# A change to a kernel

A Trainium2 kernel in Tile. Each change is traced through the code before it is run; then its result is given, and at the end why.

## The inputs

From the reference program:

~~~python
D_MODEL = 1024
BATCH = 1
SEQ = 1024
DEPTH = 1
CHUNK = 64
N_LEFT_CHUNKS = 8
HEAD_DIM = 64
N_HEADS_A = 8
N_HEADS_B = 8
WIDTH_A = N_HEADS_A * HEAD_DIM
WIDTH_B = N_HEADS_B * HEAD_DIM
MIX_WIDTH = WIDTH_A + WIDTH_B
MAX_REL = 128
Q_BLOCK = 128
D_FF = 2816
CONV_WIDTH = 3
EPS = 1e-6
NEG_INF = -1e30
kernel_name = "hybrid_chunked_stickbreaking_convffn"
_drawn_inputs = setup_inputs
def setup_inputs(seed: int = 0) -> dict:
    key = jax.random.key(seed)
    ks = jax.random.split(key, 16)
    f32 = jnp.float32
    x = jax.random.normal(ks[0], (BATCH, SEQ, D_MODEL), f32)
    norm1_g = 1.0 + 0.02 * jax.random.normal(ks[1], (DEPTH, D_MODEL), f32)
    w_in = jax.random.normal(ks[2], (DEPTH, D_MODEL, 3 * MIX_WIDTH), f32) * D_MODEL ** -0.5
    rel_bias = 0.1 * jax.random.normal(ks[3], (DEPTH, N_HEADS_A, 2 * MAX_REL + 1), f32)
    norm_a_g = 1.0 + 0.02 * jax.random.normal(ks[4], (DEPTH, WIDTH_A), f32)
    norm_b_g = 1.0 + 0.02 * jax.random.normal(ks[5], (DEPTH, WIDTH_B), f32)
    w_out = jax.random.normal(ks[6], (DEPTH, MIX_WIDTH, D_MODEL), f32) * MIX_WIDTH ** -0.5
    norm2_g = 1.0 + 0.02 * jax.random.normal(ks[7], (DEPTH, D_MODEL), f32)
    w_ffn_in = jax.random.normal(ks[8], (DEPTH, D_MODEL, 2 * D_FF), f32) * D_MODEL ** -0.5
    conv_w = jax.random.normal(ks[9], (DEPTH, CONV_WIDTH, 2 * D_FF), f32) * CONV_WIDTH ** -0.5
    conv_b = 0.01 * jax.random.normal(ks[10], (DEPTH, 2 * D_FF), f32)
    w_ffn_out = jax.random.normal(ks[11], (DEPTH, D_FF, D_MODEL), f32) * D_FF ** -0.5
    final_g = 1.0 + 0.02 * jax.random.normal(ks[12], (D_MODEL,), f32)
    return {"x": x, "norm1_g": norm1_g, "w_in": w_in, "rel_bias": rel_bias,
            "norm_a_g": norm_a_g, "norm_b_g": norm_b_g, "w_out": w_out,
            "norm2_g": norm2_g, "w_ffn_in": w_ffn_in, "conv_w": conv_w,
            "conv_b": conv_b, "w_ffn_out": w_ffn_out, "final_g": final_g}
def setup_inputs(seed=0):
    import zlib
    import numpy as np
    out = dict(_drawn_inputs(seed))
    spreads = {}
    factors = {'norm_a_g': 5.319, 'norm_b_g': 5.129, 'norm2_g': 5.023, 'conv_b': 8.0, 'final_g': 2.887}
    for name, (base, spread) in spreads.items():
        noise = np.random.default_rng([zlib.crc32(name.encode()), seed]).standard_normal(out[name].shape)
        drawn = base * np.exp(spread * noise) if base else spread * noise
        out[name] = __import__('jax').numpy.asarray(drawn.astype(out[name].dtype))
    for name, factor in factors.items():
        out[name] = (out[name] * factor).astype(out[name].dtype)
    return out
~~~

## The kernel

This version passes the check below. Parts that the changes do not touch are left out, as marked.

~~~python
from collections import deque
from contextlib import ExitStack, contextmanager
import concourse.bass as bass
import concourse.tile as tile
from concourse import mybir
from concourse._compat import with_exitstack
from concourse.masks import make_identity, make_lower_triangular
F32 = mybir.dt.float32
F32R = mybir.dt.float32r
BF16 = mybir.dt.bfloat16
AF = mybir.ActivationFunctionType
ALU = mybir.AluOpType
AX = mybir.AxisListType
P = 128
T = 1024
D = 1024
KT = 8
G = 2
GW = 512
# ... lines 20 to 24 left out
RING = 7
POOL_I = (0, 3, 6)
T_SLOTS = {
    "t2": ("s0", "s1", "s2", "s3"), "t3": ("s11", "s6", "h1", "l1"), "t4": ("h2", "l2", "x4", "x5"),
}
# ... lines 30 to 36 stand in the diff
BEHIND_V = {"V": 1.0, "S": 5.0, "D": 7.0}
RATE_B, LEAD_B = 10.0, 4.0
RATES_A, LEAD_A = (11.0, 13.0, 13.0, 13.0), 6.5
LAG = 0.25
START = 8.0
SLACK = 0.6
# ... lines 43 to 46 left out
ROW_STEP = 7
PATIENCE = 12
WARM = 10
TAIL_A = (6, 8, 4)
# ... lines 51 to 57 stand in the diff
@with_exitstack
def tile_hybrid_block(
    ctx: ExitStack,
    tc: tile.TileContext,
    xT: bass.AP,
    x_rows: bass.AP,
    consts: bass.AP,
# ... lines 65 to 70 left out
    outT: bass.AP,
):
    nc = tc.nc
    V, S, PE, GP = nc.vector, nc.scalar, nc.tensor, nc.gpsimd
    cp = ctx.enter_context(tc.tile_pool(name="cp", bufs=1))
    wp = ctx.enter_context(tc.tile_pool(name="wp", bufs=2))
    ps = ctx.enter_context(tc.tile_pool(name="ps", bufs=2, space=bass.MemoryType.PSUM))
    dp = ctx.enter_context(tc.tile_pool(name="dp", bufs=1, space=bass.MemoryType.DRAM))
    pools = {}
    @contextmanager
    def stage(name):
        with tc.tile_pool(
            name=f"{name}p", bufs=2, space=bass.MemoryType.PSUM, reuse_waits="tile"
        ) as pools["psum"]:
            with tc.tile_pool(name=f"{name}s", bufs=2, reuse_waits="tile") as pools["sbuf"]:
                yield
    def big(name):
        return pools["psum"].tile([P, 2 * GW], F32, tag="big", name=name)
    def zbank(name):
        return pools["psum"].tile([P, GW], F32, tag="z", name=name, bufs=4)
    def med(name):
        return ps.tile([P, GW], F32, tag="med", name=name)
    def pj(name):
# ... lines 94 to 103 stand in the diff
    GP.memset(ones, 1.0)
    eps = one("eps", "eps", shape=(P, 1))
    GP.memset(eps, EPS)
    def sub(out, a, b, eng=None):
        (eng or V).tensor_tensor(out=out, in0=a, in1=r32(b), op=ALU.subtract)
# ... lines 109 to 113 left out
            raw = wp.tile([P, D], F32, tag="wr", name=f"{name}_r", bufs=1)
# ... lines 115 to 120 left out
    def rows(g):
        return slice(g * GW, (g + 1) * GW)
    def mm3(outs, wh, wl, sl, mh, ml, first, last, groups=(0, 1)):
        for i, (w, t) in enumerate(((wh, mh), (wh, ml), (wl, mh))):
            for o, g in zip(outs, groups):
                PE.matmul(
                    o, w[:, sl], t[:, rows(g)],
                    start=first and i == 0, stop=last and i == 2,
                )
    def cols(k):
        return slice(k * P, (k + 1) * P)
    def root(r, sums, width):
        S.activation(r, sums, AF.Sqrt, bias=eps, scale=1.0 / width)
        V.reciprocal(r, r)
    def totals(sums, nc_, name):
        o = med(f"{name}_ms")
        for n, s in enumerate(sums):
            for c in range(nc_):
                PE.matmul(
                    o[:, 2 * c : 2 * c + 2], s[:, cols(c)], ones,
                    start=n == 0 and c == 0, stop=n == len(sums) - 1, skip_group_check=True,
                )
        return o[:, : 2 * nc_].rearrange("p (c u) -> p c u", u=2)[:, :, 0]
    def rstd(sums, c0, c1, width, rn, name):
        root(rn[:, c0:c1], totals(sums, c1 - c0, name), width)
    def across(ob, rn, c0, c1):
        for c in range(c0, c1):
            PE.transpose(ob[:, cols(c - c0)], rn[:, c : c + 1].to_broadcast([P, P]), ident)
    def spread(rn, c0, c1, rb, name):
        ob = med(f"{name}_rb")[:, : (c1 - c0) * P]
        across(ob, rn, c0, c1)
        S.copy(rb, ob)
# ... lines 153 to 157 left out
    rn3 = one("rn3", "rn3", shape=(P, 8))
    with tc.tile_pool(name="kp", bufs=2) as kp:
        def work(tag, name, dt=F32):
            return pools["sbuf"].tile([P, 2 * GW], dt, tag=tag, name=name)
        def half_work(tag, name, dt=F32, bufs=4):
            return pools["sbuf"].tile([P, GW], dt, tag=tag, name=name, bufs=bufs)
        def slot(k, name, dt=F32):
            return one(f"x{k}", name, dt, pool=cp if k < 8 else kp) if k < 8 else kp.tile(
# ... lines 166 to 196 left out
        def all_v():
# ... lines 198 to 202 left out
            def own(tag, dt=F32R, shape=(P, T)):
                return pools["sbuf"].tile(list(shape), dt, tag=tag, name=f"v_{tag}", bufs=1)
# ... lines 205 to 216 left out
            t2_low = area(wp.tile([P, D], F32R, tag="wr", name="t2l", bufs=1)) + [
                kp.tile([P, GW], F32R, tag="eb", name=f"t2l{i}") for i in range(2)
            ]
            t4_low = []
            row = area(kp.tile([P, D], F32, tag="rb", name="row", bufs=1))
# ... lines 222 to 460 left out
        class Flow:
            def __init__(self):
                self.now, self.free, self.chains = 0.0, dict.fromkeys("VSGDL", 0.0), []
            def add(self, *ops, after=(), behind=None, slack=0.0):
                c = Chain(ops, self.now + LAG + slack, after, behind, slack)
                self.chains.append(c)
                return c
            def start(self, c):
                if c.behind and not c.behind.begun or not all(a.done for a in c.after):
                    return None
                ready = max([c.t] + [a.t for a in c.after])
# ... lines 472 to 496 left out
            def emit(self, *chains):
                for c in chains:
                    while not c.done:
                        if not self.step():
                            raise RuntimeError("a chain waits for what never comes")
            def need(self, *chains):
                self.emit(*chains)
                self.now = max([self.now] + [c.t for c in chains])
# ... lines 505 to 507 left out
        def on_v(n, do, own="V"):
            return own, n / 960 + 0.075, 0.09, do
        def on_s(n, do):
            return "S", n / 1200 + 0.1, 0.1, do
# ... lines 512 to 515 left out
        class Ring:
            def __init__(self, n):
                self.users, self.last = deque([None] * n), None
            def chain(self, *ops, after=(), then=(), slack=SLACK):
# ... lines 520 to 593 left out
                        t = pools["sbuf"].tile([P, T], F32R, tag=tag, name=f"{what}_{self.n}", bufs=1)
# ... lines 595 to 597 left out
                        l = pools["sbuf"].tile([P, GW], F32R, tag="c", name=f"{what}l_{self.n}", bufs=1)
# ... lines 599 to 607 left out
        flow, raw_chains = Flow(), {}
# ... lines 609 to 661 left out
        A, B = slice(0, 64), slice(64, 128)
# ... lines 663 to 701 left out
        def project_qk(n):
            for what in ("q", "k") if n > 4 else ("k",):
# ... lines 704 to 709 left out
                for i, (g, k) in enumerate(steps):
# ... lines 711 to 722 left out
                    last = count[g] == KT
# ... lines 724 to 750 left out
        HS = (A, B)
        class BlockB:
# ... lines 753 to 792 left out
                    self.at[h] = pools["sbuf"].tile(
                        [P, T + P], F32, tag="pt", name=f"t{self.nm}_{h}"
                    )
# ... lines 796 to 805 left out
            def output(self, yy):
# ... lines 807 to 809 left out
                for j in range(nk):
                    for h in range(2):
                        off = (i + j) * P + h * 64
# ... lines 813 to 830 left out
        class BlockA:
            def __init__(self, p, i):
                self.p, self.i, self.n = p, i, p + 4
                self.nk = min(KT - i, 5)
                self.cost = self.nk / 30
                self.pr, self.chain, self.turned = [None] * 2, [None] * 2, []
            def scores(self, h):
# ... lines 838 to 840 left out
                bias, qs, nm = bias_of[p][0], cols(i), f"a{p}_{i}_{h}"
                s, mine = bigs.get(f"s{nm}")
# ... lines 843 to 847 left out
                elif nk == 1:
# ... lines 849 to 854 left out
                for o, k0, kw in regions:
                    PE.matmul(o, q[:, qs], k[:, k0 : k0 + kw], start=True, stop=False)
                    PE.matmul(o, q[:, qs], l[:, k0 : k0 + kw], start=False, stop=True)
                    flow.work(kw / 1200 + 0.03)
                bb = bias[:, h, :] if nk > 1 else bias[:, h, :P]
                if not h:
                    self.st = kp.tile([P, 6], F32, tag="st", name=f"st{nm}", bufs=4)
                st = self.st
                pr = pools["sbuf"].tile([P, 5 * P], F32, tag="ws", name=f"p{nm}", bufs=3)
# ... lines 864 to 871 left out
                def top():
                    V.tensor_reduce(
                        out=st[:, h : h + 1], in_=full, axis=AX.XY if nk == 5 else AX.X, op=ALU.max,
# ... lines 875 to 877 left out
                self.chain[h] = flow.add(
                    on_v(2 * P + 100 * (nk == 5), mask),
                    on_v(w, top),
                    on_s(w + 170, lambda: S.activation(
                        po, full, AF.Exp, bias=st[:, h : h + 1], accum_out=st[:, 2 + h : 3 + h]
                    )),
# ... lines 884 to 891 stand in the diff
                nk, nm = self.nk, f"a{self.p}_{self.i}"
                m = min(nk, 4)
                ready(self.chain[h])
                odd = self.i % 2
                if not h and not odd:
                    pts[self.p] = pools["sbuf"].tile([P, 2, 10, P], F32, tag="pt", name=f"pt{nm}", bufs=1)
                pt = self.pt = pts[self.p]
                turns = [(f"{h}", pt[:, h, 3 * odd : 3 * odd + 2 * m - 1 : 2, :], [(h, b) for b in range(m)])]
                if h and nk == 5:
                    turns.append(("2", pt[:, :, 1 if odd else 8, :], [(b, 4) for b in range(2)]))
                for name, o, parts in turns:
                    tp, mine = meds.get(f"tp{nm}_{name}")
                    for b, (src, c) in enumerate(parts):
                        PE.transpose(tp[:, cols(b)], self.pr[src][:, cols(c)], ident)
                    flow.work(0.109 * len(parts))
                    w = len(parts)
                    tp = tp[:, : w * P].rearrange("p (b c) -> p b c", c=P)
                    mine.append(flow.add(on_s(w * P, lambda o=o, tp=tp: S.copy(o, tp))))
# ... lines 910 to 920 stand in the diff
                ready(*self.turned, *mate.turned)
                parts = [(i + u, pt[:, :, 2 * u : 2 * u + 2, :], slice(0, 2 * P)) for u in range(1, min(mate.nk, 4) + 1)]
                parts.append((i, pt[:, :, 0, :], slice(0, P)))
                if mate.nk == 5:
                    parts.append((i + 5, pt[:, :, 1, :], slice(P, 2 * P)))
                for j, (c, t, q) in enumerate(parts):
                    for h in range(2):
                        PE.matmul(
                            yy[HS[h], q], v[:, c * P + h * 64 : c * P + (h + 1) * 64], t[:, h],
                            start=j == 0, stop=j == len(parts) - 1, skip_group_check=True,
# ... lines 931 to 937 stand in the diff
            for c in range(4):
                PE.matmul(
                    o[:, 2 * c : 2 * c + 2], sums[:, cols(c)], ones,
                    start=c == 0, stop=True, skip_group_check=True,
                )
            flow.work(0.9)
            o = o[:, :8].rearrange("p (c u) -> p c u", u=2)[:, :, 0]
            if extra:
                op = on_v(4, lambda: V.tensor_tensor(out=out, in0=out, in1=o, op=ALU.add))
            else:
                op = on_v(4, lambda: V.tensor_copy(out, o))
            mine.append(flow.add(op, after=extra))
            return mine[0]
        def flow_root(r, after):
            return flow.add(
                on_s(1300, lambda: S.activation(r, r, AF.Sqrt, bias=eps, scale=1.0 / 512)),
                on_v(8, lambda: V.reciprocal(r, r)),
                after=after,
            )
        def flow_spread(rn, g, rb, name):
            ob, mine = meds.get(f"{name}_rb")
            across(ob, rn, 4 * g, 4 * g + 4)
            flow.work(0.44)
            mine.append(flow.add(on_s(GW, lambda: S.copy(rb, ob))))
            return mine[0]
        def prepare_b(g):
            r = rows(g)
            for i in range(4, 8):
                if g == 0:
                    yh[i], yl[i] = hpair(i, "y")
                def begin(i=i):
                    for t, x in zip(spill[i - 4], (yh[i], yl[i])):
                        nc.sync.dma_start(r32(x[:, r]), t[:, r])
                yb_chains[i, g] = flow.add(load(512, begin), after=[spilled[i - 4]])
        def out_part(wh, wl, base, d, g, name):
            o, mine = pjs.get(f"{name}_{d}_{g}")
            for k in range(base, base + 4):
# ... lines 975 to 979 left out
                if c:
                    flow.need(c)
                off = (k - base) * 256 + (d % 2) * P
                mm3([o], wh, wl, slice(off, off + P), yh[k], yl[k], k == base, k == base + 3, (g,))
# ... lines 984 to 986 left out
            x = x2[d][:, rows(g)]
            rb, rb_chains = rb_of[base]
# ... lines 989 to 1012 left out
        rb1 = kp.tile([P, T], F32, tag="rb", name="rb1", bufs=1)
        at = {"qk": -1, "av": -1}
        zs, bs = Banks(zbank, flow.need, 4), Banks(med, flow.need)
        eb_last = [None, None]
        def product(o, own, left, what, start=True):
# ... lines 1018 to 1028 left out
        def out_in_place(n, what, t, r, after):
            x = {}
            def scale():
# ... lines 1032 to 1046 left out
        def copy_chain(do, after=()):
# ... lines 1048 to 1050 left out
        def early(n):
            own = ahead[n]
# ... lines 1053 to 1115 left out
        def first_query():
            own = ahead[0]
# ... lines 1118 to 1123 left out
            for g in range(G):
                o, mine = zs.get(f"q4_{g}")
                for k in range(KT):
                    mm3([o], lead["h"], lead["l"], cols(k), hh[k], hl[k], k == 0, k == KT - 1, (g,))
                    flow.work(0.68)
                    if (g, k) == (0, 3):
                        for i in range(2):
                            ob, his = zs.get(f"rb1_ob{i}")
# ... lines 1132 to 1163 left out
        def ready(*chains):
            for c in chains:
                while not c.done or c.t > flow.now + 0.3:
                    us = next(fill, None)
                    if us is None:
                        break
                    done[0] += us
            flow.need(*chains)
        def need(n):
            advance()
            while n not in qk_chains:
                c = next(fill)
                if c is not None:
                    done[0] += c
                advance()
            if n not in v_of:
                raise RuntimeError("v was not asked for")
# ... lines 1181 to 1187 left out
        def finish_b(n, y):
            gain, parts = c1(C_GY + 4 + n), []
# ... lines 1190 to 1211 left out
        with stage("b"):
            b_acts = [pools["sbuf"].tile([P, T], F32, tag=f"b{i}", name=f"acts{i}", bufs=1) for i in range(3)]
            first = pools["sbuf"].tile([P, T], BF16, tag="first", name="first", bufs=1)
# ... lines 1215 to 1222 left out
            for b in range(len(items) + 3):
                cur, h = items[b] if b < len(items) else (None, 0)
                step = (RATE_B / 16 if cur else DRAIN) / (1.5 if b < 2 else 3)
                if cur:
                    n = cur.n
                    if n not in yb_of:
                        need(n)
                        ready(*qk_chains[n])
                        yb_of[n] = kp.tile([P, T], F32, tag=f"y{(0, 1, 2, 1)[n]}", name=f"y{n}", bufs=1)
                        at["qk"] = n - 1
                    cur.scores(h)
# ... lines 1234 to 1238 left out
                if ending:
                    pair, ending = ending, []
                    n = pair[0].n
                    if pair[0].i == ORDER_B[0]:
                        ready(*v_chains[n])
                    yy, mine = meds.get(f"y{pair[0].nm}")
                    i0, i1 = sorted(o.i for o in pair)
                    for o in pair:
                        o.output(yy[:, cols(o.i == i1)])
                    def copy(y=yb_of[n], yy=yy, i0=i0, i1=i1):
                        S.copy(
                            y.rearrange("p (c t) -> p c t", t=P)[:, i0 : i1 + 1 : i1 - i0, :],
                            yy[:, : 2 * P].rearrange("p (c t) -> p c t", t=P),
                        )
                    mine.append(flow.add(on_s(2 * P, copy)))
                    y_chains.setdefault(n, []).append(mine[0])
                    if pair[-1].i == ORDER_B[-1]:
# ... lines 1256 to 1258 left out
                        finish_b(n, yb_of[n])
# ... lines 1260 to 1267 left out
        a_stage = stage("a")
        a_stage.__enter__()
        blocks = [BlockA(p, i) for p in range(4) for i in range(KT)]
# ... lines 1271 to 1279 stand in the diff
            def copy():
                if i % 4 == 1:
                    yq_of[p] = kp.tile([P, GW], F32, tag="sq", name=f"yq{p}_{i}", bufs=1)
                V.tensor_tensor(
                    out=yq_of[p][:, (i % 4 - 1) * P : (i % 4 + 1) * P], in0=yy[:, : 2 * P],
                    in1=x["t"][:, : 2 * P], op=ALU.mult,
                )
# ... lines 1287 to 1290 left out
            c = fs.chain(on_s(2 * P, spread), on_v(2 * P, copy), then=yq_chains, slack=0.0)[1]
            mine.append(c)
            yq_chains[0] = c
            if i % 4 == 1:
                return
            if i == 3:
                yh[p] = kp.tile([P, T], F32R, tag=f"y{p}", name=f"yh{p}", bufs=1)
                if p < 2:
                    yl[p] = work("wq", f"yl{p}", F32R)
                else:
                    yl[p] = kp.tile([P, T], F32R, tag="v", name=f"yl{p}", bufs=4)
                if p == 0:
                    sq_of[0] = kp.tile([P, T], F32, tag="y3", name="sq_a", bufs=1)
            gain, yhr, ylr, sq = c1(C_GY + p), yh[p][:, r], yl[p][:, r], sq_of[0][:, r]
            def low():
                V.scalar_tensor_tensor(
                    out=ylr, in0=yq_of[p], scalar=gain, in1=r32(yhr), op0=ALU.mult, op1=ALU.subtract
                )
            ops = [
                on_s(GW, lambda: S.activation(yhr, yq_of[p], AF.Copy, scale=gain)),
# ... lines 1311 to 1317 stand in the diff
        for b in range(len(blocks) + 2):
            cur = blocks[b] if b < len(blocks) else None
            turning = blocks[b - 1] if 0 <= b - 1 < len(blocks) else None
            ending = blocks[b - 2] if 0 <= b - 2 < len(blocks) else None
            step = (cur.cost * RATES_A[cur.p] if cur else DRAIN) / 4
            if b == len(blocks):
                at["qk"] = 7
            if cur and cur.i == 0:
                n, p = cur.n, cur.p
                at["qk"] = n - 1
                need(n)
                ready(*qk_chains[n])
            advance()
            if cur and cur.i == 4 and cur.p < 3:
                need(cur.n + 1)
            if b in (2, 3):
                g = b - 2
                rn_chains["b", g] = flow_totals(yb_of[0][:, rows(g)], f"nb_{g}", rn2[:, 4 * g : 4 * g + 4])
                if g == 1:
                    rn_chains["b"] = flow_root(rn2, [rn_chains["b", g] for g in range(G)])
            if cur and cur.p == 0 and cur.i in (3, 6):
                load_v(cur.i // 3 + 5)
            if cur and cur.i == 2:
                if cur.p < 3:
                    load_bias(cur.p + 1)
                if cur.p == 1:
                    flow.need(rn_chains["b"])
                    rbb = kp.tile([P, T], F32, tag="v", name="rbb", bufs=4)
# ... lines 1346 to 1355 stand in the diff
                if ending and h == 0 and ending.i % 2:
                    if ending.i == 1:
                        ready(*v_chains[ending.n])
# ... lines 1359 to 1361 left out
                    for j in range(2):
                        blocks[b - 3 + j].spread(yy[:, cols(2 + j)])
# ... lines 1364 to 1371 left out
        for _ in range(TAIL_A[0]):
# ... lines 1373 to 1376 left out
        for _ in w_missed:
# ... lines 1378 to 1381 left out
        done_a = flow_root(rn3, [rn_chains["a", g] for g in range(G)])
        rba = kp.tile([P, T], F32, tag="rb", name="rba", bufs=1)
        for _ in range(TAIL_A[1]):
            next(fill, None)
        flow.need(done_a)
        rba_chains = []
        rb_of[0] = rba, rba_chains
        for g in range(G):
            for _ in range(TAIL_A[2]):
                next(fill, None)
            rba_chains.append(flow_spread(rn3, g, rba[:, rows(g)], f"na_{g}"))
        for _ in fill:
# ... lines 1394 to 1397 left out
        def norm_part(d, r, accs, pool, name):
            x2_part(x2, d, r, accs, pool, name)
        def x2_part(x2, d, r, accs, pool, name, sq=None):
            own = KT - len(accs)
            if d == 0 or d > own:
                S.activation(accs[max(d - own, 0)], x2[d][:, r], AF.Square)
            else:
                if sq is None:
                    sq = pool.tile([P, GW], F32, tag="sq", name=f"{name}_sq{d}", bufs=1)
                sq = sq[:, : r.stop - r.start]
                S.activation(sq, x2[d][:, r], AF.Square)
# ... lines 1409 to 1415 stand in the diff
            rstd(accs[g], 4 * g, 4 * g + 4, D, rn1, f"n2_{g}")
            yield
            ob = med(f"n2_{g}_rb")
            across(ob, rn1, 4 * g, 4 * g + 4)
            low = []
            for i, k in enumerate(K_ORDER[g]):
                if g == 0:
                    hp2[k] = hpair(k, "h2", H2_TAGS.get(k))
                f, (h, l) = x2[k][:, r], (t[:, r] for t in hp2[k])
                V.scalar_tensor_tensor(
                    out=f, in0=f, scalar=c1(C_G2 + k), in1=ob, op0=ALU.mult, op1=ALU.mult
# ... lines 1427 to 1431 left out
                if i == KT - 1:
# ... lines 1433 to 1438 left out
            S.copy(up_w[ct][0], up_r[ct])
        def first_low(ct):
            sub(up_w[ct][1], up_r[ct], up_w[ct][0])
# ... lines 1442 to 1448 stand in the diff
                    for ct in (0, NF):
                        nc.sync.dma_start(up_r[ct], w_up[ct])
                if g == 0 and d % 2 == 0:
# ... lines 1452 to 1459 left out
                if first is not None:
                    first_high(first)
                nc.sync.dma_start(x2_d[d][:, rows(g)], x2[d][:, rows(g)])
# ... lines 1463 to 1473 stand in the diff
        def minus(out, a, b, eng):
            eng.tensor_tensor(out=out, in0=a, in1=b, op=ALU.subtract)
        def plus(out, a, b, eng):
            eng.tensor_tensor(out=out, in0=a, in1=b, op=ALU.add)
        def piece(src, name, eng=None):
            h, l = [fp.tile([P, GW], F32R, tag=t, name=f"{name}{t}", bufs=RING) for t in ("ph", "pl")]
# ... lines 1480 to 1489 left out
        class Left:
# ... lines 1491 to 1505 left out
            def make(self, what, eng=None):
# ... lines 1507 to 1509 left out
                elif what == "s2":
                    minus(g[:, lo], v[:, lo], g[:, lo], eng or V)
                elif what == "s4":
# ... lines 1513 to 1515 left out
            def high(self, what):
                h, l = [
                    fp.tile([P, GW], F32R, tag=t, name=f"u{what}_{self.f}{t}", bufs=RING)
# ... lines 1519 to 1537 left out
        def combine_all(what):
            low = None
            for k in range(4 if what == "t4" else 0):
                minus(x2[k + 4][:, lo], x2[k + 4][:, lo], x2[k + 4][:, hi], V)
# ... lines 1542 to 1557 left out
        def product(o, f, left, what, start=True):
            wh, wl = up_p[f].pop(left)
            for k in range(4):
                bh, bl = right(what, k)
                for i, (w, t) in enumerate(((wh, bh), (wh, bl), (wl, bh))):
                    PE.matmul(
                        o, w[:, cols(k)], t, start=start and k == 0 and i == 0,
                        stop=k == 3 and i == 2, skip_group_check=True,
                    )
        class Finish:
# ... lines 1568 to 1571 left out
            def first(self, w):
# ... lines 1573 to 1575 left out
                S.activation(t, self.c[w], AF.Identity, bias=c1(C_CB + ct), scale=c1(C_W2 + ct))
            def taps(self, w):
                ct, o, t = self.ct(w), self.c[w], self.t[w]
                for lag, c in ((1, C_W1), (2, C_W0)):
                    V.scalar_tensor_tensor(
                        out=t[:, : T - lag], in0=o[:, lag:], scalar=c1(c + ct),
                        in1=t[:, : T - lag], op0=ALU.mult, op1=ALU.add,
# ... lines 1583 to 1585 left out
            def gate(self):
                V.tensor_tensor(out=self.t["v"], in0=self.t["v"], in1=self.t["g"], op=ALU.mult)
                nc.sync.dma_start(act_d[self.f], self.t["v"])
        def up_first():
            o = {(g, ct): zbank(f"u{ct}_{g}") for g in range(G) for ct in (0, NF)}
            c = {f: (at("s7", f"cg{f}"), at("s8", f"cv{f}")) for f in (0,)}
# ... lines 1592 to 1597 stand in the diff
                w1[n] += [piece(raws[n][:, r], f"up1_{n}{i}") for i, r in enumerate(halves)]
            def plain(o, w, k, g, first, last, r=None):
                wh, wl = w
                for i, (a, t) in enumerate(((wh, 0), (wh, 1), (wl, 0))):
                    PE.matmul(
                        o, a[:, cols(k if r is None else r)], hp2[k][t][:, rows(g)],
                        start=first and i == 0, stop=last and i == 2,
                    )
# ... lines 1606 to 1612 stand in the diff
                        next(norms[1])
                    plain(o[0, ct], up_w[ct], k, 0, k == 0, k == KT - 1)
                    n += 1
                S.copy(c[0][ct // NF][:, lo], o[0, ct])
# ... lines 1617 to 1622 left out
            for i, k in enumerate(K_ORDER[1]):
                for ct in (0, NF):
                    plain(o[1, ct], up_w[ct], k, 1, i == 0, i == KT - 1)
# ... lines 1626 to 1641 left out
            def product_1(n, bank):
                os = [bank(f"u1_{n}{g}") for g in range(G)]
                for k in range(KT):
                    for g in range(G):
                        plain(os[g], w1[n][k // 4], k, g, k == 0, k == KT - 1, k % 4)
                return lambda: [S.copy(c[1][n][:, rows(g)], os[g]) for g in range(G)]
# ... lines 1648 to 1800 left out
        def prepare_down(entry):
# ... lines 1802 to 1804 left out
            a, b, nm = None, None, f"{p}_{i}"
# ... lines 1806 to 1853 left out
        ready = iter([(i, p) for _, i, p in entries])
        steps = {}
        def step_down():
            e = next(ready, None)
# ... lines 1858 to 1868 left out
        waiting = []
        def freed(i, p):
# ... lines 1871 to 1877 left out
            elif i == 5 and p in (5, 6):
# ... lines 1879 to 1890 left out
        def last_down(chunk, x2):
            accs = [
                at(where[1 + i // 2, 2 + i % 2], f"n3_acc{i}") for i in range(4)
            ]
            res = [
                at(where[7, i], f"res{i}").rearrange("p (d t) -> p d t", d=4) for i in range(2)
            ]
            sqs = [at(where[8, i], f"n3_sq{i}") for i in range(2)]
            def final(c0, c_end):
# ... lines 1900 to 1925 stand in the diff
                        todo.pop(0)
            todo = []
            for c0, c_end in LAST:
                sl = slice(c0 * P, c_end * P)
                for d in range(KT):
                    o = (med if d % 2 else pj)(f"dnl_{d}_{c0}")[:, : (c_end - c0) * P]
                    for n, f in enumerate(chunk):
                        (wh, wl), (xh, xl) = last_w[f], last_x[f]
                        for i, (w, t) in enumerate(((wh, xh), (wh, xl), (wl, xh))):
                            PE.matmul(
# ... lines 1936 to 1945 stand in the diff
                    elif d in (2, 3, 4):
                        go(1)
                todo.append(final(c0, c_end))
# ... lines 1949 to 1959 stand in the diff
                load_up(f + 2)
            left = Left(f + 1) if f + 1 < NF else None
            if left:
                def after(n):
                    pass
            else:
                for n, slot in enumerate(("wr", "h0", "s4", "s5")):
                    load_down(0, n, slot)
                def after(n):
# ... lines 1969 to 1976 left out
                    if n == 3:
                        for p, slot in zip(range(1, 5), ("x6", "x7", "x0", "x1")):
                            load_down(p, 2, slot)
                        for p, slot in zip(range(1, 5), ("x2", "x3", "h3", "l3")):
# ... lines 1981 to 1985 left out
        for d, slot in enumerate(("h4", "l4", "h5", "l5", "h6", "l6", "h7", "l7")):
# ... lines 1987 to 1989 left out
        for n, (c, i, p) in enumerate(entries):
            ps_ = CHUNKS[c]
            if p == ps_[0]:
                if i == 2:
                    bank[c, i] = bank[c, 0]
                elif i in (3, 6):
# ... lines 1996 to 2008 left out
            for m in range(4):
                for j, (w, t) in enumerate(((wh, xh), (wh, xl), (wl, xh))):
                    PE.matmul(
                        o[m], w[:, cols(m)], t,
                        start=i in (0, 1, 4, 5) and p == ps_[0] and j == 0,
                        stop=p == ps_[-1] and j == 2, skip_group_check=True,
# ... lines 2015 to 2030 left out
        with tc.manual_schedule(engines={V.engine, GP.engine}):
            last_down([2 * NP, 2 * NP + 1], x2n)
    pe_order.__exit__(None, None, None)
def _layout(inputs):
    import numpy as np
    def a(name):
        return np.asarray(inputs[name])
    def cols(v):
        return v.reshape(-1, P).T
    def tiles(w):
        k, n = w.shape
        return w.reshape(k // P, P, n // P, P).transpose(2, 1, 0, 3).reshape(n // P, P, k)
    w_in = a("w_in")[0]
    w_v = np.concatenate([w_in[:, 2560:3072], w_in[:, 1024:1536]], axis=1)
    w_out = a("w_out")[0].reshape(2, 4, P, 4, 2 * P)[::-1].transpose(0, 3, 2, 1, 4).reshape(8, P, D)
    w_v = w_v.reshape(8, P, D)
    rel = a("rel_bias")[0]
    idx = np.clip(np.arange(2 * P)[None, :] - np.arange(P)[:, None], -P, P) + P
    conv_w = a("conv_w")[0]
# ... lines 2050 to 2057 stand in the diff
    )
    return {
        "xT": a("x")[0, ::-1].T.reshape(KT, P, T),
        "x_rows": a("x")[0, ::-1].reshape(KT, P, D),
        "consts": consts,
        "toep": rel[:, idx].transpose(1, 0, 2),
# ... lines 2064 to 2069 left out
def kernel(**inputs):
# ... lines 2071 to 2075 left out
    for name, v in _layout(inputs).items():
        v = _np.ascontiguousarray(v)
        arrays[f"in_{name}_dram"] = v
        args.append(
            nc.dram_tensor(f"in_{name}_dram", v.shape, mybir.dt.from_np(v.dtype), kind="ExternalInput").ap()
        )
    out = nc.dram_tensor("out_0_dram", (KT, P, T), F32, kind="ExternalOutput").ap()
# ... lines 2083 to 2086 left out
~~~

## The check

Each version is built for the chip and then run in the instruction-level simulator with its race detector on. The run must end, and the outputs must be finite and agree with the reference within bounds. A version can fail by a data race, a semaphore race, a deadlock, NaN or inf, wrong values, a read of memory that it has not written, or a refusal by the build. The simulator fills memory that was never written with NaN and refuses most reads of bytes that still belong to an earlier tile. Tile gives a tile its slot at its first write; tiles of one tag take their slots in the order in which the code first writes them, while other ready work may be reordered; a deadlock over slots is found when the kernel is built. The race detector takes semaphore waits and drains, with what follows from them, as order. Queue order serves between TensorE's matmuls and transposes, except in the row-tile case below; on another engine it does not order a compute instruction's write after an earlier compute instruction's read, whatever the distance. It also counts as data races, when nothing orders them, two engines on one PSUM bank and 32-partition quadrant, reads included; two matmuls from different row tiles of one tiling mode into one bank and quadrant; and two Pool instructions in which different Q7 cores both read or both write the same 16 partitions, the cores being counted from each operand's start partition. A wait on an engine's compute instruction covers its earlier compute instructions. Most reads of SBUF or PSUM bytes last written under another tensor's name are refused, padding included.

## Change 1, to the kernel above

~~~diff
--- before.py
+++ after.py
@@ -30,7 +30,8 @@
 CHUNKS = (range(5), range(5, 10))
 LAST = ((0, 3), (3, 6), (6, 8))
 ORDER_B = (7, 0, 6, 1, 5, 2, 4, 3)
-POOL_D = {3: (2,), 6: (6, 7), 8: (2, 4)}
+POOL_D = {3: (2,), 6: (6, 7)}
+ENDS = ((0, 0), (4, 0), (2, 1), (6, 0))
 BACK, BACK_STEP = 1.0, 0.6
 BEHIND_V = {"V": 1.0, "S": 5.0, "D": 7.0}
 BACK, BACK_STEP = 1.0, 0.6
@@ -51,7 +52,7 @@
 X2_TAGS = ("h1", "l1", "h2", "l2", "x4", "x5", "h0", "l0")
 LATE_W = ("wo6", "wo7")
 H2_TAGS = {0: ("x6", "x7"), 1: ("x0", "x1"), 2: ("x2", "x3")}
-C_G1, C_G2, C_GY, C_GF, C_W0, C_W1, C_W2, C_CB, C_TB = 0, 8, 16, 24, 32, 76, 120, 164, 208
+C_G1, C_G2, C_GY, C_GF, C_TB, C_W0, C_W1, C_W2, C_CB = 0, 8, 16, 24, 32, 40, 84, 128, 172
 C_N = 216
 def r32(ap):
     return ap.bitcast(F32)
@@ -94,10 +95,12 @@
         return ps.tile([P, GW], F32, tag="pj", name=name)
     def one(tag, name, dt=F32, shape=(P, T), pool=cp):
         return pool.tile(list(shape), dt, tag=tag, name=name)
-    cst = one("cst", "cst", shape=(P, C_N))
-    nc.scalar.dma_start(cst, consts[:, :C_N])
+    cst = one("cst", "cst", shape=(P, C_W0))
+    nc.scalar.dma_start(cst, consts[:, :C_W0])
+    conv = {}
     def c1(off):
-        return cst[:, off : off + 1]
+        t, off = (cst, off) if off < C_W0 else (conv["t"], off - C_W0)
+        return t[:, off : off + 1]
     ident = one("ident", "ident", shape=(P, P))
     make_identity(nc, ident)
     ones = one("ones", "ones", shape=(P, 2))
@@ -884,8 +887,15 @@
                     after=[bias_of[p][1]],
                 )
                 if h:
+                    odd = i % 2
+                    if not odd:
+                        shares[p] = pools["sbuf"].tile([P, 2, 2, 64], F32, tag="sh", name=f"sh{nm}", bufs=1)
+                    self.share = shares[p][:, odd]
+                    def widen(o=self.share):
+                        S.copy(o, st[:, 4:6].rearrange("p (h c) -> p h c", c=1).to_broadcast([P, 2, 64]))
                     self.scale = flow.add(
-                        on_v(8, lambda: V.reciprocal(st[:, 4:6], st[:, 2:4])), after=self.chain
+                        on_v(8, lambda: V.reciprocal(st[:, 4:6], st[:, 2:4])), on_s(P, widen),
+                        after=self.chain,
                     )
                 mine.append(self.chain[h])
             def turn(self, h):
@@ -910,11 +920,7 @@
                     self.turned += mine
             def spread(self, rr):
                 flow.need(self.scale)
-                for h in range(2):
-                    PE.matmul(
-                        rr[HS[h], :], self.st[:, 4 + h : 5 + h].to_broadcast([P, 64]), ident,
-                        start=True, stop=True, skip_group_check=True,
-                    )
+                PE.transpose(rr, self.share.rearrange("p h c -> p (h c)"), ident)
                 flow.work(0.11)
             def output(self, yy, mate):
                 i, v, pt = self.i, v_of[self.n], self.pt
@@ -931,7 +937,7 @@
                         )
                     flow.work(0.109 * (q.stop - q.start) / P)
                 flow.work(0.15)
-        pts, x2, yh, yl, yb_of, yq_of, bias_of = {}, {}, {}, {}, {}, {}, {}
+        shares, pts, x2, yh, yl, yb_of, yq_of, bias_of = {}, {}, {}, {}, {}, {}, {}, {}
         rb_of, sq_of, y_chains, x2_chains, yb_chains = {}, {}, {}, {}, {}
         def flow_totals(sums, name, out, extra=()):
             o, mine = meds.get(f"{name}_ms")
@@ -1271,9 +1277,10 @@
         run(LEAD_A)
         last_sum, rn_chains, yq_chains = {}, {}, [None]
         def add_last(g):
-            flow.need(yq_chains[0])
+            own = yq_of[3] if g else sq_of[0][:, rows(0)]
+            flow.need(last_sum[3, g])
             rn_chains["a", g] = flow_totals(
-                yq_of[3], f"na{g}", rn3[:, 4 * g : 4 * g + 4], [rn_chains["a", g]]
+                own, f"na{g}", rn3[:, 4 * g : 4 * g + 4], [rn_chains["a", 1]] if g else ()
             )
         def collect(p, i, yy, mine):
             r, ops = rows(i // 4), []
@@ -1311,7 +1318,7 @@
                 on_v(GW, low, "VL"),
                 on_s(GW, lambda: S.activation(yq_of[p] if p else sq, yq_of[p], AF.Square)),
             ]
-            if 0 < p < 3:
+            if 0 < p < 3 or p and not r.start:
                 ops.append(on_g(GW, lambda: GP.tensor_tensor(out=sq, in0=sq, in1=yq_of[p], op=ALU.add)))
             yq_chains[0] = flow.add(*ops, after=[c])
             last_sum[p, i // 4] = yq_chains[0]
@@ -1346,10 +1353,9 @@
                     rb_of[4] = rbb, [
                         flow_spread(rn2, g, rbb[:, rows(g)], f"nb_{g}") for g in range(G)
                     ]
-            if cur and cur.p == 3 and cur.i in (3, 4):
-                g = cur.i - 3
-                ready(last_sum[2, g])
-                rn_chains["a", g] = flow_totals(sq_of[0][:, rows(g)], f"na_{g}", rn3[:, 4 * g : 4 * g + 4])
+            if cur and cur.p == 3 and cur.i == 4:
+                ready(last_sum[2, 1])
+                rn_chains["a", 1] = flow_totals(sq_of[0][:, rows(1)], "na_1", rn3[:, 4:8])
             for h in range(2):
                 if cur:
                     cur.scores(h)
@@ -1409,7 +1415,7 @@
                 GP.tensor_tensor(out=accs[0], in0=accs[0], in1=sq, op=ALU.add)
         wa = []
         acc0 = kp.tile([P, 2 * GW], F32, tag="v", name="n2_acc0", bufs=4)
-        accs = {0: [acc0[:, rows(i)] for i in range(2)]}
+        accs = {0: [acc0[:, rows(0)]]}
         hp2 = [None] * KT
         def second_norm(g):
             r = rows(g)
@@ -1442,7 +1448,7 @@
         for g in range(G):
             if g == 1:
                 at1 = wp.tile([P, 2 * GW], F32, tag="wr", name="n2_at1", bufs=1)
-                accs[1] = [at1[:, rows(i)] for i in range(2)]
+                accs[1] = [at1[:, rows(0)]]
             for d in range(KT):
                 if (g, d) == (0, 5):
                     up_r = {ct: kp.tile([P, D], F32, tag="v", name=f"up{ct}_r", bufs=4) for ct in (0, NF)}
@@ -1463,11 +1469,12 @@
                 norm_part(d, rows(g), accs[g], kp, f"n2_{g}")
                 if first is not None:
                     first_low(first)
-                for _ in range((0, (1, 1, 1, 1, 1, 1, 1, 2)[d])[g]):
+                for _ in range((0, (0, 1, 1, 1, 1, 1, 2, 2)[d])[g]):
                     next(norms[0])
         a_stage.__exit__(None, None, None)
     with stage("ffn"):
         fp = pools["sbuf"]
+        conv["t"] = fp.tile([P, C_N - C_W0], F32, tag="conv", name="conv", bufs=1)
         def at(slot, name, dt=F32):
             pool = wp if slot == "wr" else fp if slot[0] == "s" else cp
             return pool.tile([P, T], dt, tag=slot, name=name, bufs=1)
@@ -1592,6 +1599,7 @@
             raws = [at(t, f"up1_r{i}") for i, t in enumerate(("s9", "s10"))]
             for t, ct in zip(raws, (1, NF + 1)):
                 nc.sync.dma_start(t, w_up[ct])
+            nc.sync.dma_start(conv["t"], consts[:, C_W0:C_N])
             load_up(2)
             w1 = [[], []]
             def weights1(n):
@@ -1606,7 +1614,7 @@
             n = 0
             for ct in (0, NF):
                 for k in range(KT):
-                    if n == 5:
+                    if n == 6:
                         next(norms[1])
                         weights1(0)
                     if n >= 10:
@@ -1900,26 +1908,37 @@
                 sl = slice(c0 * P, c_end * P)
                 last = accs[: {3: 1, 6: 2, 8: 4}[c_end]]
                 rstd([a[:, sl] for a in last], c0, c_end, D, rn2, f"n3_{c0}")
+                if c_end == KT:
+                    for d in range(4, KT):
+                        gain(d)
                 yield
                 n = (c_end - c0) * P
                 ob = zbank(f"n3_{c0}_rb")[:, :n]
                 across(ob, rn2, c0, c_end)
                 rb = fp.tile([P, GW], F32, tag="eb", name=f"n3_{c0}_rbs", bufs=1)[:, :n]
                 S.copy(rb, ob)
+                if c_end == KT:
+                    for a, g in ENDS:
+                        y = res[a // 4][:, a % 4 : a % 4 + 2, :]
+                        f = (rb if g else ob).rearrange("p (o t) -> p o t", o=1).to_broadcast([P, 2, n])
+                        (GP if g else V).tensor_tensor(out=y, in0=y, in1=f, op=ALU.mult)
+                        nc.sync.dma_start(outT[a : a + 2, :, sl].rearrange("d p t -> p d t"), y)
+                    return
                 pool_d = POOL_D[c_end]
                 for d in range(KT) if c_end == 6 else sorted(range(KT), key=lambda d: d not in pool_d):
-                    x = x2[d][:, sl]
-                    y = res[d // 4][:, d % 4, :] if c_end == KT else x
+                    x = y = x2[d][:, sl]
                     if d in pool_d:
                         GP.tensor_tensor(out=y, in0=x, in1=rb, op=ALU.mult)
                     else:
                         V.scalar_tensor_tensor(
                             out=y, in0=x, scalar=c1(C_GF + d), in1=ob, op0=ALU.mult, op1=ALU.mult
                         )
-                    if c_end < KT:
-                        nc.sync.dma_start(outT[d][:, sl], y)
+                    nc.sync.dma_start(outT[d][:, sl], y)
                     if d not in pool_d:
                         yield
+            def gain(d):
+                y = res[d // 4][:, d % 4, :]
+                S.activation(y, y, AF.Copy, scale=c1(C_GF + d))
             def go(steps):
                 for _ in range(steps):
                     while todo and next(todo[0], 1):
@@ -1936,10 +1955,14 @@
                                 o, w[:, cols(d)], t[:, sl], start=n == 0 and i == 0,
                                 stop=n == len(chunk) - 1 and i == 2,
                             )
-                    V.tensor_tensor(out=x2[d][:, sl], in0=x2[d][:, sl], in1=o, op=ALU.add)
+                    y = x2[d][:, sl] if c_end < KT else res[d // 4][:, d % 4, :]
+                    V.tensor_tensor(out=y, in0=x2[d][:, sl], in1=o, op=ALU.add)
                     last = accs[: {3: 1, 6: 2, 8: 4}[c_end]]
-                    x2_part(x2, d, sl, [a[:, sl] for a in last], None, f"n3_{c0}", sqs[d % 2][:, :GW])
-                    if d in POOL_D[c_end]:
+                    x2_part({d: y}, d, slice(0, y.shape[1]), [a[:, sl] for a in last], None, f"n3_{c0}", sqs[d % 2][:, :GW])
+                    if c_end == KT:
+                        if d < 4:
+                            gain(d)
+                    elif d in POOL_D[c_end]:
                         S.activation(x2[d][:, sl], x2[d][:, sl], AF.Copy, scale=c1(C_GF + d))
                     if c_end < KT:
                         go((d > 1) + 2 * (d == KT - 1))
@@ -1949,11 +1972,6 @@
             go(3)
             next(todo[-1])
             go(20)
-            for i in range(4):
-                nc.sync.dma_start(
-                    outT[2 * i : 2 * i + 2, :, sl].rearrange("d p t -> p d t"),
-                    res[i // 2][:, 2 * (i % 2) : 2 * (i % 2) + 2, :],
-                )
         done = up_second(up_first())
         for f in range(3, NF):
             if f + 2 < NF:
@@ -2050,8 +2068,8 @@
     consts = np.concatenate(
         [
             cols(a("norm1_g")[0]), cols(a("norm2_g")[0]), cols(a("norm_a_g")[0]),
-            cols(a("norm_b_g")[0]), cols(a("final_g")), cols(conv_w[0]), cols(conv_w[1]),
-            cols(conv_w[2]), cols(a("conv_b")[0]), np.broadcast_to(rel[:, -1], (P, 8)),
+            cols(a("norm_b_g")[0]), cols(a("final_g")), np.broadcast_to(rel[:, -1], (P, 8)),
+            cols(conv_w[0]), cols(conv_w[1]), cols(conv_w[2]), cols(a("conv_b")[0]),
             np.zeros((P, GW), np.float32),
         ],
         axis=1,
~~~

### Trace

1. Hunks in order.
 - `POOL_D` loses key 8; `ENDS` is new.
 - Constant offsets are reordered, `C_TB` now before the conv taps.
 - `cst` shrinks to [P,40]; `c1` splits between `cst` and `conv["t"]`.
 - `scores` gains an [P,2,2,64] tile, tag "sh", bufs 1, and a ScalarE `widen`.
 - `spread` becomes one `PE.transpose` into a yy column block; `shares` dict is added.
 - `add_last`, the Pool add condition in `collect`, and the totals at p == 3 change.
 - `accs` for norm 2 drop from two to one per g; the `next(norms[0])` table shifts.
 - `conv["t"]` [P,176] in the ffn SBUF pool, with a DMA in `up_first`; `n == 5` becomes `n == 6`.
 - `final`, `gain`, the last chunk's writes into `res`, and the output DMAs change.
 - `_layout` reorders the columns of consts.

2. Constants. Each conv block is 2*2816/128 = 44 columns. `_layout` gives 8+8+4+4+8 = 32, then 8 rel columns to 40, then 40, 84, 128, 172, ending at 216 = `C_N`. `C_G1..C_GF` stay at 0, 8, 16, 24. All five later offsets agree with the new tuple. `c1(C_W0 + ct)` takes `conv["t"]` at off-40, and the DMA loads `consts[:, C_W0:C_N]`, 176 columns, equal to the tile. Offsets match.

3. Who writes `conv["t"]` before its readers? `nc.sync.dma_start(conv["t"], consts[:, C_W0:C_N])` stands near the top of `up_first`. The printed readers are `Finish.first` and `Finish.taps`, which need `self.c[w]`, full product results copied later (`S.copy(c[0]...)`). Before the ffn stage the printed `c1` calls use C_GY, C_G2 only. `load_bias` is left out, but C_TB lies below 40, inside `cst`. Left-out lines that index `cst` directly cannot be seen.

4. Space. Stage a: `sh` is 256*4 = 1024 B, `cst` gives back 704 B, net +320 B. Ffn: +704 -704 = 0. Growth is small and the total cannot be formed.

5. `widen`. `st[:, 4:6]` viewed as [P,2,1], broadcast to [P,2,64]; output `shares[p][:, odd]` is [P,2,64]. The ScalarE operands are both in SBUF. The chain runs it after the reciprocal of both heads. Even i creates the tile, odd i reuses it with the same p, since KT = 8 pairs evenly. `spread` calls `flow.need(self.scale)`, whose last op is `widen`, so the write is emitted before the transpose.

6. `PE.transpose(rr, share as [P,128], ident)`. Result: rr[j, q] = share[q, j], with j < 64 head 0 and j >= 64 head 1. The old matmuls gave rr[HS[h], q] = st[q, 4+h]. Same numbers. It is a full 128x128 fp32 operation, so no different row tiles appear. Does it harm the open sums in the same yy bank? The PSUM page of the Trainium skill says a start clears bits over the bank and quadrants written, not data. The old pair of start=True matmuls together cleared the same four quadrants, and `output` is one uninterrupted call, so no group is cut in the middle whichever side the spreads stand.

7. Slot of "sh" with bufs=1. Pair (0,1) is read at b=3, h=0. Block 2's `widen` belongs to a chain added at b=2, h=1. Could it be emitted before the spread at b=3? Its chain takes mask 0.45, max 0.74, exp 0.78 us and more, so often it comes later, but nothing printed forbids earlier. If earlier, its first write waits for the old tile's two transposes. Do those transposes wait on that write? They need share 0 and 1 (written), the yy bank, and preceding PE work: scores of block 3, which need earlier banks freed by exp of other chains. Those are separate ScalarE instructions, which Tile may issue ahead of the waiting `widen` unless a left-out `manual_schedule` holds ScalarE; the printed nested `manual_schedule` names only V and GP, and `pe_order` names PE. No VectorE op reads the share. The opening of `pe_order` is left out; if it held ScalarE too, this would be the place for a cycle.

8. `add_last`. For p=3, i=3, `p and not r.start` is true, so the Pool adds the square into sq rows 0; `last_sum[3, 0]` is that chain. g=0 totals sq rows 0 with `extra=()` and copies into rn3[:, 0:4], now its first write. For p=3, i=7, r.start=512, no add; yq_of[3] holds the square, and g=1 adds its total to `rn_chains["a", 1]`, made at p=3, i=4 from `last_sum[2, 1]`. Each of the four squares counts once per half. The calls are left out; the old body needed yq_of[3] complete for g=0, so `collect` of i=3 had already run. `done_a` reads both keys.

9. Norm 2 sums. `own = KT - len(accs)` = 7, so d=0 writes accs[0] and d=1..7 go through sq and the Pool add. `d > own` never holds, so no index beyond 0. `totals` takes n=0 as both first and last. The unused half of the tile is not read by the printed lines. Tables: 1*7+2 = 9 before, 0+5+4 = 9 after. norms[1] gets one step at n=6 and the rest from n>=10, the same count as before.

10. Last chunk values. n = 256, res views have t = 1024/4 = 256. `y = res[d//4][:, d%4, :]` is [P,256]; `x2_part({d: y}, d, slice(0, 256), ...)` reads exactly it; in earlier chunks shape[1] is 384, also right. own = 4: d=0 writes accs[0], d=1..4 add, d=5,6,7 write accs[1..3], all four totalled. Gain: d=0..3 after the square, d=4..7 after `rstd` in `final`; each once. The square reads y before the in-place gain, on one engine, ordered by Tile's WAR tracking.

11. Scaling. `ENDS` covers d pairs 0, 4, 2, 6. Operands [P,2,256] against [P,1,256] broadcast. VectorE takes one PSUM input (`ob`); the Pool takes `rb`, SBUF. `S.copy(rb, ob)` and the VectorE reads share a bank; Tile serialises engines on one bank. Result gain*x*rstd, as before.

12. `final` for c_end 8 now has one yield. Does `next(todo[-1])` find a list already emptied? final3 yields 1+7 = 8; chunk 2 makes 6+2 = 8 steps, leaving it at its last yield. In the last chunk three `go(1)`: the first pops final3 and brings final6 to yield 1, then 2 and 3. `go(3)` gives 4, 5, 6 of its 1+6 = 7. `next(todo[-1])` starts final8. `go(20)`: yield 7, then final6 ends and final8 finishes, with all res written. `while todo` guards the rest. `POOL_D[8]` is reached nowhere: `return` and the `if c_end == KT` arm precede both lookups.

13. `res` is now first written at d=0 of the last chunk instead of in `final`. Its slots are where[7, 0] and where[7, 1]. If `last_w` or `last_x` lay there, the d=0 add would wait for matmuls of d=7, whose banks wait on V: a cycle. The placement of those is left out, while sqs in where[8, i] are already written in the first chunk, which speaks for these entries being free by then.

14. Weighing. No printed line yields a fault. Riskiest new access: the early write of `res` through `V.tensor_tensor(out=y, ...)`, whose slot placement is unseen; next, the single "sh" slot, closed by the transposes not depending on the later `widen`. The generator count closes at `go(20)`. The forecast is a pass, with a slot deadlock as the leftover risk.

Verdict before the run: it passes the check (chance of passing: 82 in 100).

### Result

The version deadlocked.

~~~text
DeadlockException: Deadlock detected!
Tile wo4_r_5338 (needed by I-5339, InstDMACopy from kernel.py::629) is waiting for a slot of tag 'wr' of pool 'wp' (bufs=1); all of that tag's slots are held by wo6_r_5048.
Tile yh3_5139 (needed by I-5164, InstActivation from kernel.py::1317) is waiting for a slot of tag 'y3' of pool 'kp' (bufs=1); all of that tag's slots are held by sq_a_3768.
Tile sa3_6_1_5184 (needed by I-5185, InstMatmult from kernel.py::859) is waiting for a slot of tag 'big' of pool 'ap' (bufs=2); all of that tag's slots are held by sa3_5_1_5148, sa3_6_0_5172.
If the tiles on a line above must be live at the same time, raise bufs= for their tag or give some of them another tag.
  line 2101, in kernel: with tile.TileContext(nc, schedule_with_timeline_sim=True) as tc:
~~~

## Trying a fix

The message's `yh3_5139`, first written by I-5164 at line 1317, waits for the one `y3` slot of `kp`, held by `sq_a_3768`. `collect(3, 3)` orders its chain as high copy into `yh[3]`, `low`, square, then the Pool add. The widened condition `0 < p < 3 or p and not r.start` makes that last add touch `sq_a`, and `add_last(0)` reads it later still. So `sq_a` cannot be released before `yh3` is written, nor `yh3` written before the release. The old totals at p == 3 had read `sq_a` before. The `wr` and `big` waits are likely work queued behind this one. This repair is to finish with `sq_a` before the high copy, without the separate total. Rows 1 of `yl[3]` can hold the sum: `low` fills them only in `collect(3, 7)`, so no new space is needed.

~~~diff
--- before.py
+++ after.py
@@ -1278,5 +1278,5 @@
         last_sum, rn_chains, yq_chains = {}, {}, [None]
         def add_last(g):
-            own = yq_of[3] if g else sq_of[0][:, rows(0)]
+            own = yq_of[3] if g else r32(yl[3][:, rows(1)])
             flow.need(last_sum[3, g])
             rn_chains["a", g] = flow_totals(
@@ -1319,5 +1319,11 @@
                 on_s(GW, lambda: S.activation(yq_of[p] if p else sq, yq_of[p], AF.Square)),
             ]
-            if 0 < p < 3 or p and not r.start:
+            if p == 3 and not r.start:
+                held = r32(yl[p][:, rows(1)])
+                ops = [
+                    on_s(GW, lambda: S.activation(held, yq_of[p], AF.Square)),
+                    on_g(GW, lambda: GP.tensor_tensor(out=held, in0=sq, in1=held, op=ALU.add)),
+                ] + ops[:2]
+            elif 0 < p < 3:
                 ops.append(on_g(GW, lambda: GP.tensor_tensor(out=sq, in0=sq, in1=yq_of[p], op=ALU.add)))
             yq_chains[0] = flow.add(*ops, after=[c])
~~~

The square and Pool add now precede the high copy, and the totals of `sq_a` rows 1 are issued at i == 4, before `collect(3, 3)`. Nothing later reads `sq_a`, so `yh3` gets its slot. Space and operation counts stay. `yl3` is first written slightly earlier, and its rows 1 stay busy until `add_last(0)`, likely called before `collect(3, 5)` as the old body required. The early `res` write could still hide a second fault; a pass is likelier. Chance of passing: 76 in 100.

The patched version was refused by the build.

~~~text
DOES NOT COMPILE: [INTERNAL_ERROR] [NCC_INLA001] Unhandled exception with message: === BIR verification failed ===
Reason: Instruction output is consumed by FP32r matmult I-5416 but is not rounded to FP32r
Instruction: I-5164
Opcode: Activation
Instruction Source: (Activation: I-5164)Source Kernel "kernel:"File "kernel.py",line 1324
Output index: 0
Argument AP:
Access Pattern: [[1024,128],[1,512]]
Offset: 512
Memory Location: {yl3_5140}@SB<0,183232>(128x4096)#Internal DebugInfo: <yl3_5140||[128, 1024]>
[cut]
~~~

### A second try, on top of the first

The first cause was right, but the patch fell short: the schedule now goes through without the slot deadlock, and the build then refuses the storage it chose. I-5164 at line 1324 is the new square; its output is `yl3_5140` at offset 512, width 512, which is rows 1 of `yl[3]`, written as plain F32 through `r32`. I-5416 reads that memory as an FP32r matmul operand, so the build wants each of its writers rounded, although `low` rewrites those rows first. Rounding the squares would cost accuracy in the norm. A plain F32 tile is needed. Tag `rb` of `kp` fits: `rb1` likely has its last reads by then, `ready(*qk_chains[n])` and `ready(*v_chains[n])` having passed for n = 7, and `rba` follows only after `done_a`. The message's tail is cut.

~~~diff
--- before.py
+++ after.py
@@ -1278,5 +1278,5 @@
         last_sum, rn_chains, yq_chains = {}, {}, [None]
         def add_last(g):
-            own = yq_of[3] if g else r32(yl[3][:, rows(1)])
+            own = yq_of[3] if g else sq_of[3]
             flow.need(last_sum[3, g])
             rn_chains["a", g] = flow_totals(
@@ -1320,5 +1320,5 @@
             ]
             if p == 3 and not r.start:
-                held = r32(yl[p][:, rows(1)])
+                held = sq_of[3] = kp.tile([P, GW], F32, tag="rb", name="sq_a3", bufs=1)
                 ops = [
                     on_s(GW, lambda: S.activation(held, yq_of[p], AF.Square)),
~~~

The squares no longer touch an FP32r operand, and the order that freed `sq_a` before `yh3` stays. `rb` is already sized for [P, T], so 512 columns add no space. `sq_a3` is released by the totals of g = 0, which `done_a` awaits before `rba` is written, so no cycle shows. A left-out late reader of `rb1` could still block it, and the simulator has not yet run this version; a pass is likelier. Chance of passing: 77 in 100.

The patched version passed the check.

The run confirms the order with `sq_a3` in `rb`, though not on a chip, and the early `res` write brought no second fault. The patch cures the fault: `sq_a` has its last use before `yh3`. The separate rows-0 total stays dropped; for p = 3, i = 3 the high copy and `low` now follow the square and the Pool add. That `rb1` had finished was a guess at left-out lines.

## Why change 1 failed

The deciding rule comes from the message and from the slot rule stated with the check: a tile's first write waits until the old holder of its slot has no accesses left. Before the change, the bound `0 < p < 3` and the two totals at p = 3, `cur.i` = 3 and 4, kept the last use of `sq_of[0]` ahead of the write to `yh[3]`, whose tag `f"y{p}"` is the same `y3`. After it, the Pool add on `sq_a` reads a square that overwrites `yq_of[3]` in place, and that square must wait for the high copy and `low`, which read `yq_of[3]`. So the last accesses of `sq_a` depend on the first write of `yh[3]`.

The second run adds a limit: the build refused an unrounded ScalarE output in memory that an FP32r matmul reads, so `yl[3]` could not hold the plain F32 square. The second try's "each of its writers" is wider than that message: the printed `prepare_b` fills `yh` and `yl` by DMA through `r32`, and the kernel passes.

On a chip. The build stops while the instructions are being ordered, so no program exists and nothing reaches a chip.

On a chip. The build stops while the instructions are being ordered, so no program exists and nothing reaches a chip.

The trace in hindsight. Step 8 left out the slot of `sq_a`. It says "the Pool adds the square into sq rows 0" and checks the order of the chains, the keys that `done_a` reads and that each square counts once. It assumed `sq_a` could keep its slot and never looked at tags. The printed `collect` shows both sides: `kp.tile([P, T], F32, tag="y3", name="sq_a", bufs=1)` and `tag=f"y{p}"`, which is `y3` at p = 3.

The old order was safe because `collect` for i = 3 comes when block 3 is ending, two blocks later, at `cur.i` = 5, after both old totals. The call of `collect` is left out; its place is inferred from the printed `ending` branch, which handles `yy`.

Step 14's "No printed line yields a fault" is therefore false. It placed the leftover slot risk at `res` and `sh`, and the message names neither. The patched version keeps the early `res` write and the single `sh` slot, and it passes.

To carry over. When a change adds a later read or write of a long-lived tile, list every tile of its tag with the tag's f-string evaluated for each loop value. Then check that the new access does not depend, through data, the reuse of a buffer or a fixed issue order, on the first write of the tile that is to take its slot.
